# A change to a kernel

A Trainium2 kernel in raw Bass. Each change is traced through the code before it is run; then its result is given, and at the end why.

## The inputs

From the reference program:

~~~python
D_MODEL = 1024
BATCH = 1
SEQ = 256
DEPTH = 2
HEAD_DIM = 64
MEM_LEN = 256
MEM_HEADS = 4
MEM_WIDTH = MEM_HEADS * HEAD_DIM
MIX_WIDTH = D_MODEL
CONV_CH = MIX_WIDTH - MEM_WIDTH
CONV_WIDTH = 31
SWA_Q_HEADS = 12
SWA_KV_HEADS = 4
SWA_GROUP = SWA_Q_HEADS // SWA_KV_HEADS
SWA_Q_WIDTH = SWA_Q_HEADS * HEAD_DIM
SWA_KV_WIDTH = SWA_KV_HEADS * HEAD_DIM
WINDOW = 128
BLOCK = 128
D_FF_DENSE = 2816
N_EXPERTS = 8
TOP_K = 2
D_FF_EXPERT = 3584
N_EVEN = (DEPTH + 1) // 2
N_ODD = DEPTH // 2
RMS_EPS = 1e-6
LN_EPS = 1e-5
ALIBI_MAX_BIAS = 8.0
NEG_INF = -1e30
ROT_DIM = HEAD_DIM // 4
ROPE_THETA = 500000.0
DIL_GROUPS = ((128, 1), (512, 4), (2048, 16))
HEADS_PER_DIL_GROUP = 2
N_HEADS_A = len(DIL_GROUPS) * HEADS_PER_DIL_GROUP
N_HEADS_B = 6
N_HEADS_M = 4
MOBA_BLOCK = 256
MOBA_TOPK = 3
MOBA_Q_CHUNK = 32
N_MEM = 256
D_FF = 4 * D_MODEL
N_BRANCH = 3
WIDTH_A = N_HEADS_A * HEAD_DIM
WIDTH_A_OUT = HEADS_PER_DIL_GROUP * HEAD_DIM
WIDTH_B = N_HEADS_B * HEAD_DIM
def setup_inputs(seed=0):
    out = dict(first_inputs(seed))
    for name, value in second_inputs(seed + 1).items():
        if name != "x":
            out[name + "_2"] = value
    return out
def setup_inputs(seed=0):
    import zlib
    import numpy as np
    out = dict(_drawn_inputs(seed))
    spreads = {}
    factors = {'mem_norm_g': 4.192,
     'mem_k_norm_g': 8.0,
     'cv_memq_norm_g': 8.0,
     'sw_q_norm_g': 3.449,
     'sw_k_norm_g': 3.804,
     'sw_memq_norm_g': 8.0,
     'norm_mix_2': 3.961,
     'norm_mem_2': 8.0}
    for name, (base, spread) in spreads.items():
        noise = np.random.default_rng([zlib.crc32(name.encode()), seed]).standard_normal(out[name].shape)
        drawn = base * np.exp(spread * noise) if base else spread * noise
        out[name] = jnp.asarray(drawn.astype(out[name].dtype))
    for name, factor in factors.items():
        out[name] = (out[name] * factor).astype(out[name].dtype)
    return out
~~~

## The kernel

This version passes the check below. Parts that the changes do not touch are left out, as marked.

~~~python
import numpy as np
import concourse.bass as bass
from concourse import mybir
from contextlib import ExitStack
F32, F32R, I32 = mybir.dt.float32, mybir.dt.float32r, mybir.dt.int32
ACT, ALU, AX = mybir.ActivationFunctionType, mybir.AluOpType, mybir.AxisListType
P = 128
T = 2
S = T * P
D = 1024
KD = D // P
HD = 64
EPS, LN_EPS = 1e-6, 1e-5
# ... lines 14 to 21 stand in the diff
FF2 = 4096
TURN = 8
MAXJOB = 2 * TURN + 2
SLOTS = 4
# ... lines 26 to 28 left out
LOOK = 3
QKV2 = 2560
TILES_SMX = 6
TILES = TILES_SMX + 4
BIG = 3.0e38
FULL = [2, 2, 2, 2]
# ... lines 35 to 39 left out
PER_JOB = dict(p=PANELS_M, g=16, t=8, n=0, h=0, s=0, a=0, r=0, v=0, o=0, u=0, k=0, va=0, vd=2)
PER_TURN = {k: TURN * v for k, v in PER_JOB.items()}
PER_TURN["vd"] = 3 * TURN // 2
# ... lines 43 to 49 stand in the diff
def columns(table):
    at, out = 0, {}
    for name, n in table.items():
# ... lines 53 to 64 left out
    for i, (at, n) in enumerate(plan):
# ... lines 66 to 70 left out
SLOTS_MEM = [(6, 1), (8, 1)]
# ... lines 72 to 76 left out
def pair_stats(stat, i, n):
    lows = stat[:, 96:108] if n > 1 else stat[:, 80 + 4 * (i % 4):84 + 4 * (i % 4)]
# ... lines 79 to 81 left out
def build(nc, d):
    ctx = ExitStack()
    with ctx:
        cursor = [16512]
        def sb(name, shape, dt, at=None):
            size = int(np.prod(shape[1:])) * 4
            if at is None:
                at = cursor[0]
                cursor[0] += (size + 31) // 32 * 32
            return nc.alloc_sbuf_tensor_at(name, shape, dt, offset=at)
        raw = sb("raw", [P, SLOTS, 1024], F32)
        qkT = sb("qkT", [P, 14, S], F32)
# ... lines 94 to 98 left out
        xhi = sb("xhi", [P, KD, S], F32R)
        xlo = sb("xlo", [P, KD, S], F32R)
        region = cursor[0]
# ... lines 102 to 108 left out
        outhi = sb("outhi", [P, T, 512], F32R, region + 45056)
        outlo = sb("outlo", [P, T, 512], F32R, region + 49152)
        z = sb("z", [P, T, QKV2], F32, region)
# ... lines 112 to 122 stand in the diff
        mkv = sb("mkv", [P, T, 512], F32)
        mkT = sb("mkT", [P, 2, S], F32)
        SMX = sb("SMX", [P, TILES_SMX, T, S], F32)
        scratch = SMX[:, :, :, :].rearrange("p a c d -> p (a c d)")
        pt_at = cursor[0]
        sb("PT", [P, 2, 2 * S], F32)
        sg = sb("sg", [P, 2, 512], F32)
        PT = sb("PT2", [P, 2, 2, 2 * S], F32, pt_at)
# ... lines 131 to 133 left out
        zeros = sb("zeros", [P, 1], F32)
        nsink = sb("nsink", [P, 12], F32)
        smx_at = pt_at - TILES_SMX * T * S * 4
        morehi = sb("morehi", [P, EXTRA, 1024], F32R, region)
# ... lines 138 to 145 stand in the diff
        def norm_cols(w, back=0):
            c = 2 * ((w.n["n"] - back) % 4)
            return stat[:, c:c + T]
# ... lines 149 to 167 left out
        def sp(name, a=0, n=None):
            c, m = SM[name]
            return small[:, c + a:c + a + (m if n is None else n)]
# ... lines 171 to 173 left out
        ident = co("ident")
        mask = {k: co(k) for k in ("dist", "win", "dil4", "dil16", "causal")}
        L = [ctx.enter_context(nc.psum_tensor(f"L{i}", [P, 512], F32)) for i in range(4)]
        SC = [ctx.enter_context(nc.psum_tensor(f"SC{i}", [P, 512], F32)) for i in range(2)]
        TB = [ctx.enter_context(nc.psum_tensor(f"TB{i}", [P, 512], F32)) for i in range(2)]
        def sem(name):
            return ctx.enter_context(nc.semaphore(name))
        class Signals:
            def __init__(self, q):
# ... lines 183 to 186 left out
                self.used = sem(q + "used")
# ... lines 188 to 190 left out
                self.tfree = sem(q + "tfree")
                self.nss = sem(q + "nss")
# ... lines 193 to 198 left out
                self.zrdy = sem(q + "zrdy")
# ... lines 200 to 217 left out
        A, B = Signals("a_"), Signals("b_")
        s_deep = [sem(f"s_deep{i}") for i in range(DEEP)]
        s_gf = sem("s_gf")
        s_in = [sem(f"s_in{i}") for i in range(4)]
        s_masks = sem("s_masks")
        s_mem2 = sem("s_mem2")
        s_out = sem("s_out")
# ... lines 225 to 231 stand in the diff
        s_xr = sem("s_xr")
        s_x1 = sem("s_x1")
        s_mean = sem("s_mean")
        s_cen = sem("s_cen")
        s_lsq = sem("s_lsq")
        s_lvar = sem("s_lvar")
        s_dg = sem("s_dg")
        s_rall = sem("s_rall")
        s_lsc = sem("s_lsc")
        s_lhi = sem("s_lhi")
        s_llo = sem("s_llo")
        s_lnp = sem("s_lnp")
# ... lines 244 to 284 left out
        def home(w, p):
# ... lines 286 to 291 left out
            before = p - 1
# ... lines 293 to 300 left out
        class Walk:
# ... lines 302 to 313 left out
            def at(self, kind, plus=0):
                v = self.n[kind] + plus
                return v if self.it is None else self.it * self.per[kind] + v
# ... lines 317 to 326 left out
            def end(self, kinds):
# ... lines 328 to 330 left out
            def mark(self, ins):
                self.n[self.key] += 1
                ins.then_inc(self.chain, 1)
                return self.at(self.key)
            def need(self, value):
                self.e.wait_ge(self.chain, value)
# ... lines 337 to 369 left out
        def _(e):
# ... lines 371 to 378 left out
            e.dma_start(mbuf[:, :, :], d["mem"].rearrange("(t p) n -> p t n", p=P)).then_inc(s_in[3], 16)
# ... lines 380 to 383 left out
            e.wait_ge(A.tdone, 8)
            e.dma_start(mbuf[:, :, :], d["mem2"].rearrange("(t p) n -> p t n", p=P)).then_inc(s_mem2, 16)
            rest = PANELS_A - first
            turns = rest // SLOTS
            with e.Fori(0, turns) as k:
                for i in range(SLOTS):
                    p = first + i
                    e.wait_ge(A.lo, k * SLOTS + (p + 1))
                    e.dma_start(raw[:, p % SLOTS, :], d["w1"][bass.ds(k * SLOTS + p, 1)].rearrange("a p n -> p (a n)")
                                ).then_inc(A.raw[p % SLOTS], 16)
# ... lines 394 to 396 left out
            def expert_panel(expert, panel, slot, split):
                e.wait_ge(A.lo, split)
# ... lines 399 to 413 left out
            def later_panel(i, panel, split):
                e.wait_ge(B.lo, split)
                e.dma_start(raw[:, i, :], d["wm"][bass.ds(panel, 1)].rearrange("a p n -> p (a n)")).then_inc(B.raw[i], 16)
# ... lines 417 to 424 left out
            e.wait_ge(B.zrdy, 2)
            e.dma_start(mbuf[:, 0, :], d["gfin"]).then_inc(s_gf, 16)
# ... lines 427 to 431 left out
        def _(e):
            e.memset(halfneg[:, :], -0.5).then_inc(s_lnp, 1)
            e.wait_ge(s_lnp, 1)
            def power(ready, v, src, n, done):
                e.wait_ge(ready, v)
                e.tensor_tensor(src, src, halfneg[:, 0:1].to_broadcast([P, n]), ALU.pow).then_inc(done, 1)
            def row(w):
                power(w.s.nms, w.at("n", 1), norm_cols(w), T, w.s.nr)
                w.n["n"] += 1
            def heads(w, nh, at=32):
# ... lines 442 to 461 stand in the diff
                                          ALU.mult, ALU.mult)
                ins.then_inc(s_bias, 1)
            row(w)
# ... lines 465 to 482 left out
            R = scratch
# ... lines 484 to 537 left out
        def _(e):
            act = nc.scalar.activation
            def split_to(w, target):
                while w.split < target:
# ... lines 542 to 551 left out
                    hi, _, before = home(w, p)
# ... lines 553 to 555 left out
            def chunk(w, np_, last):
                w.n["p"] += np_
                split_to(w, min(w.n["p"] + LOOK, last))
                w.n["g"] += 1
# ... lines 560 to 574 left out
            def turned_group(w, q, gain, out=None):
                e.wait_ge(w.s.tdone, w.at("t", 1))
                bank = TB[w.n["t"] % 2]
                for kk in range(2):
                    k = 2 * q + kk
                    i = act((xhi if out is None else out)[:, k, :], bank[:, kk * S:(kk + 1) * S], ACT.Copy,
                            scale=1.0 if gain is None else gain(k))
                i.then_inc(w.s.thi, 1)
                w.n["t"] += 1
# ... lines 584 to 591 left out
            def head_squares(w, parts):
                e.wait_ge(*parts[0])
                for src, dst in parts[1]:
                    i = act(dst, src, ACT.Square)
                i.then_inc(w.s.hsq, 1)
                w.n["h"] += 1
            def turned_heads(w, groups):
                for dst, n, scale in groups:
                    e.wait_ge(w.s.tdone, w.at("t", 1))
                    bank = TB[w.n["t"] % 2][:, 0:n * S].rearrange("p (a s) -> p a s", s=S)
                    act(dst[:, :, 0:P], bank[:, :, 0:P], ACT.Copy, scale=scale).then_inc(w.s.thi, 1)
                    w.n["t"] += 1
# ... lines 604 to 612 left out
            def attention(w, pairs, slots, out=output_bank, between=None, parts=False, wide=False):
                plan = score_slots(slots)
                def exps(i, heads=(0, 1)):
# ... lines 616 to 620 left out
                    for x in heads:
                        if n == 1:
                            e.wait_ge(w.s.sfree, w.at("s", plan[i][2] + x + 1 + 4))
                        for t in range(T):
                            c = score_cols(causal, t)
                            s = score_tile(at + x)[:, t, 0:c] if n == 1 else SMX[:, at + 3 * x:at + 3 * x + 3, t, 0:c]
                            ins = act(s, s, ACT.Exp, bias=top[:, 2 * x + t:2 * x + t + 1], scale=-1.0,
                                      accum_out=den[:, 2 * x + t:2 * x + t + 1])
# ... lines 629 to 642 left out
                def pair_out(i):
                    e.wait_ge(w.s.oturn, w.at("o", 1))
                    act(chi[:, pairs[i][3], :], out(w, w.n["o"])[:, S:2 * S], ACT.Copy).then_inc(w.s.ohi, 1)
# ... lines 646 to 651 left out
                def wide_out(i):
                    e.wait_ge(w.s.scaled, w.at("o", 1))
                    act(chi[:, pairs[i][3], :], att[:, w.n["o"] % 2, :], ACT.Copy).then_inc(w.s.ohi, 1)
# ... lines 655 to 683 left out
            e.dma_start(const[:, 0:MASKS], d["const"][:, 0:MASKS]).then_inc(s_in[0], 16)
            e.dma_start(small[:, :], d["small"]).then_inc(s_in[1], 16)
            e.drain().then_inc(A.inv, 2)
# ... lines 687 to 690 left out
            e.wait_ge(s_in[2], 16)
            act(junk[:, 0, :], h[:, 0, :], ACT.Square, accum_out=norm_cols(w)[:, 0:1]).then_inc(w.s.nss, 1)
# ... lines 693 to 695 left out
            act(hn[:, 1, :], h[:, 1, :], ACT.Copy, scale=norm_cols(w, 1)[:, 1:2]).then_inc(s_xr, 1)
            e.wait_ge(s_in[1], 16)
# ... lines 698 to 701 left out
            def sigmoids(c):
                complete(w)
                g = w.n["g"] - 1
                if c >= 1:
                    e.wait_ge(s_ev, c)
                for f in range(2):
# ... lines 708 to 753 stand in the diff
            for q in range(2):
                split_to(w, w.n["p"] + q)
                turned_group(w, q, lambda k: sp("cvf", k, 1))
# ... lines 757 to 759 left out
            for c in range(FF1 // 256):
                chunk(w, 4, last)
                e.wait_ge(s_gr, c + 1)
                act(sg[:, c % 2, :], sg[:, c % 2, :], ACT.Silu).then_inc(s_silu, 1)
# ... lines 764 to 1021 left out
        def _(e):
            v = nc.vector
            def split_to(w, target):
                while w.split < target:
                    p = w.split
                    w.split += 1
                    q = p + 1
                    slots, loaded, first = w.ring
                    slot = (p - first) % len(loaded)
                    if w.lead is not None and p < DEEP:
                        slots, slot = deep, p
                    e.wait_ge(w.s.hi, q if w.it is None else w.it * w.per["p"] + q)
                    hi, lo, _ = home(w, p)
                    v.tensor_tensor(lo, slots[:, slot, :], hi.bitcast(F32), ALU.subtract).then_inc(w.s.lo, 1)
            def chunk(w, np_, last):
                w.n["p"] += np_
                split_to(w, min(w.n["p"] + LOOK, last))
                e.wait_ge(w.s.used, w.at("p", SLOTS))
                e.wait_ge(w.s.free, w.at("g", 2))
                w.n["g"] += 1
                return L[2 * ((w.n["g"] - 1) % 2)], L[2 * ((w.n["g"] - 1) % 2) + 1]
# ... lines 1043 to 1064 left out
            def turned_group(w, q, gain, out=None):
                hi, lo = (xhi, xlo) if out is None else out
                e.wait_ge(w.s.thi, w.at("t", 1))
                bank = TB[w.n["t"] % 2]
                for kk in range(2):
                    k = 2 * q + kk
                    i = v.scalar_tensor_tensor(lo[:, k, :], bank[:, kk * S:(kk + 1) * S],
                                               1.0 if gain is None else gain(k), hi[:, k, :].bitcast(F32),
                                               ALU.mult, ALU.subtract)
                i.then_inc(w.s.tfree, 1)
                w.n["t"] += 1
# ... lines 1076 to 1086 left out
            def head_sums(w, sq, c, n):
                e.wait_ge(w.s.hsq, w.at("h", 1))
                for t in range(T):
                    m = w.mark(v.reduce_sum(stat[:, c + t * n:c + (t + 1) * n],
                                            sq[:, t, :].rearrange("p (a k) -> p a k", k=HD), axis=AX.X))
                w.need(m)
                v.tensor_scalar(stat[:, c:c + T * n], stat[:, c:c + T * n], 1.0 / HD, EPS, ALU.mult, ALU.add
                                ).then_inc(w.s.hms, 1)
                w.n["h"] += 1
            def head_scale(w, rows, c, n, norm_index):
                e.wait_ge(w.s.hr, norm_index + 1)
                for t in range(T):
                    x = rows[:, t, :].rearrange("p (a k) -> p a k", k=HD)
                    r = stat[:, c + t * n:c + (t + 1) * n].unsqueeze(2).to_broadcast([P, n, HD])
                    i = v.tensor_tensor(x, x, r, ALU.mult)
                i.then_inc(w.s.zrdy, 1)
            def turned_heads(w, groups):
                for dst, n, scale in groups:
                    e.wait_ge(w.s.thi, w.at("t", 1))
                    bank = TB[w.n["t"] % 2][:, 0:n * S].rearrange("p (a s) -> p a s", s=S)
                    v.tensor_scalar(dst[:, :, P:S], bank[:, :, P:S], scale, None, ALU.mult).then_inc(w.s.tfree, 1)
                    w.n["t"] += 1
# ... lines 1109 to 1117 left out
            def attention(w, pairs, slots, out=output_bank, scored=None, between=None, parts=False, bank=None, wide=False):
# ... lines 1119 to 1122 left out
                def scores(i, part=None):
# ... lines 1124 to 1126 left out
                    lows, top, _, _ = pair_stats(stat, i, n)
                    if user is not None:
                        e.wait_ge(w.s.rdone, w.at("r", r0 - w.n["r"] + plan[user][2] + 2 * len(pairs[user][0])))
                    for j in range(n) if part is None else (part,):
                        for x in range(2):
                            e.wait_ge(w.s.sdone, w.at("s", x + 1))
                            tile = score_tile(at + x if n == 1 else at + 3 * x + j)
                            for t in range(T):
                                c = score_cols(causal, t)
                                ins = v.tensor_tensor_reduce(
                                    out=tile[:, t, 0:c], in0=bank(w, x)[:, t * S:t * S + c], in1=masks[j](x, t, c),
                                    op0=ALU.add, op1=ALU.min, scale=-1.0, scalar=starts[x],
                                    accum_out=lows[:, 4 * j + 2 * x + t:4 * j + 2 * x + t + 1])
# ... lines 1140 to 1227 left out
            e.drain().then_inc(A.lo, SLOTS)
            e.drain().then_inc(A.free, 2)
            e.drain().then_inc(A.tfree, 2)
# ... lines 1231 to 1236 stand in the diff
            e.wait_ge(s_x1, 16)
            w.link(v.tensor_tensor_reduce(out=junk[:, 1, :], in0=h[:, 1, :], in1=h[:, 1, :], op0=ALU.mult, op1=ALU.add,
                                          scale=1.0, scalar=0.0, accum_out=norm_cols(w)[:, 1:2]))
            mean_square(w)
            split_to(w, 1)
            e.wait_ge(w.s.nr, 1)
            e.wait_ge(s_in[2], 16)
# ... lines 1244 to 1249 stand in the diff
            router = sp("router").rearrange("p (k n) -> p k n", n=NE)
            v.tensor_copy(rr[:, :, 0, :], router).then_inc(s_pre, 1)
            e.wait_ge(s_pre, 5)
            v.tensor_tensor(rr[:, :, 1, :], router, rr[:, :, 0, :].bitcast(F32), ALU.subtract).then_inc(s_pre, 1)
            for q in range(4):
# ... lines 1255 to 1284 stand in the diff
                    i = v.scalar_tensor_tensor(u[:, 2 * c + f, PAD:PAD + S], banks[0][:, f * S:(f + 1) * S],
                                               sp("bglu", 2 * c + f, 1), sg[:, 0, f * S:(f + 1) * S], ALU.add, ALU.mult)
# ... lines 1287 to 1315 stand in the diff
                i = v.tensor_scalar(mkv[:, t, :], banks[t][:, :], norm_cols(w, 1)[:, t:t + 1], None, ALU.mult)
# ... lines 1317 to 1365 stand in the diff
            add_rows(w, banks, 0, s_h)
            w.n["p"] += 2
            for q in range(2):
# ... lines 1369 to 1378 left out
            i.then_inc(s_dg, 1)
            per_token = rall[:, :].unsqueeze(1).to_broadcast([P, 2, S])
            pair = lambda x: x.rearrange("p (a s) -> p a s", s=S)
            for c in range(FF1 // 256):
                banks = chunk(w, 4, last)
                if c == 0:
                    e.wait_ge(s_rall, 2)
# ... lines 1386 to 1389 left out
                e.sem_inc(A.free)
# ... lines 1391 to 1394 left out
                v.tensor_tensor(flo[:, 2 * c:2 * c + 2, :], x.rearrange("p (a s) -> p a s", s=S),
                                fhi[:, 2 * c:2 * c + 2, :].bitcast(F32), ALU.subtract).then_inc(s_frdy, 1)
# ... lines 1397 to 1405 left out
            def evicted(c, banks):
# ... lines 1407 to 1411 left out
                e.sem_inc(A.free)
                e.sem_inc(s_ev)
# ... lines 1414 to 1476 left out
            R = scratch
# ... lines 1478 to 1482 left out
            v.tensor_tensor(stack, co("ident", 0, NE), co("ident", NE, NE), ALU.add)
# ... lines 1484 to 1551 left out
                    i = v.scalar_tensor_tensor(xlo[:, k, :], SC[q % 2][:, a * S:(a + 1) * S], sp("swf", k, 1),
                                               xhi[:, k, :].bitcast(F32), ALU.mult, ALU.subtract)
# ... lines 1554 to 1844 left out
        def _(e):
# ... lines 1846 to 1911 left out
            def warm(n, bank):
                for i in range(n):
                    mm(bank[:, 0:S], ident, const[:, 0:S], start=True, stop=True)
            def turn(w, tiles):
                e.wait_ge(w.s.tfree, w.at("t", 1))
                for c, src in tiles:
                    i = tr(TB[w.n["t"] % 2][:, c:c + P], src, ident)
                i.then_inc(w.s.tdone, 1)
                w.n["t"] += 1
            def turn_group(w, src, q):
                turn(w, [(kk * S + t * P, src[:, t, (2 * q + kk) * P:(2 * q + kk + 1) * P])
                         for kk in range(2) for t in range(T)])
            def turn_rows(w, src, ready):
                e.wait_ge(*ready)
                for q in range(3):
                    turn_group(w, src, q)
                def before(panel):
                    if panel == 1:
                        turn_group(w, src, 3)
                    e.wait_ge(w.s.tfree, w.at("t", max(panel - 1, 0)))
                return before
# ... lines 1933 to 1938 left out
            def late(w, src, ready):
                def before(panel):
# ... lines 1941 to 1961 left out
            def attention(w, pairs, slots, out=output_bank, scored=None, between=None, parts=False, bank=None, wide=False):
                plan = score_slots(slots)
                spare = 2 if bank is not None or not (parts or wide) and scored is None else 4
# ... lines 1965 to 2061 left out
            e.drain().then_inc(A.used, SLOTS)
            e.drain().then_inc(A.rcopy, 2)
            e.drain().then_inc(A.pv, 2)
# ... lines 2065 to 2118 stand in the diff
                for kk in range(2):
                    k = 2 * j + kk
                    for t in range(T):
                        row = slice(t * P, (t + 1) * P)
                        for q, (x, y) in enumerate(((chi, whi), (chi, wlo), (clo, whi))):
                            i = mm(L[2 * ((w.n["g"] + c) % 2) + t][:, :], x[:, k, row], y[:, slot, kk * 512:(kk + 1) * 512],
                                   start=(k == 0 and q == 0), stop=(k == KD - 1 and q == 2))
# ... lines 2126 to 2144 stand in the diff
            e.wait_ge(s_h, 1)
            for q in range(2):
                turn_group(w, h, q)
# ... lines 2148 to 2150 left out
            def spread(panel):
                if panel == 0:
                    e.wait_ge(s_dg, 2)
                    for t in range(T):
                        ins = mm(SC[0][:, t * P:(t + 1) * P], ones, sg[:, 1, t * P:(t + 1) * P], start=True, stop=True)
                    ins.then_inc(s_rall, 1)
            for c in range(FF1 // 256):
                chunk_features(w, before=(rows, spread)[c] if c < 2 else None)
            chunk_tokens(w, fhi, flo, [2] * (FF1 // 256), before=lambda i: e.wait_ge(s_frdy, i + 1))
# ... lines 2160 to 2172 left out
            scores, scored, transposes, values = attention(
                w, [window_pair(p) for p in range(6)] + mem_pairs(8), SLOTS_SWA, wide=True,
                bank=rotated_bank(w.n["g"] + 1))
            def first_scores(panel):
                if panel == 2:
                    e.wait_ge(w.s.tfree, w.at("t", 2))
                    e.wait_ge(A.zrdy, 3)
# ... lines 2180 to 2188 left out
            e.wait_ge(A.zrdy, 4)
            window_head(2)
            window_head(3)
            for i in range(10):
                if i == 3:
                    e.wait_ge(A.zrdy, 5)
# ... lines 2195 to 2219 left out
            def logits(begin, end):
                for k in range(begin, end):
                    mm(SC[0][0:2 * NE, 0:S], rr[:, k].rearrange("p a n -> p (a n)"), xhi[:, k, :],
                       start=(k == 0), stop=False, skip_group_check=True)
                    i = mm(SC[0][0:NE, 0:S], rr[:, k, 0], xlo[:, k, :], start=False, stop=(k == KD - 1),
                           skip_group_check=True)
# ... lines 2226 to 2335 left out
            for l in range(2):
# ... lines 2337 to 2464 left out
                def used(i):
# ... lines 2466 to 2486 left out
                def out_panel(c, j):
                    e.wait_ge(w.s.lo, w.at("p", 1 + SLOTS))
                    banks = L[2 * ((w.n["g"] + c) % 2):2 * ((w.n["g"] + c) % 2) + T]
                    products(banks, xhi, xlo, 2 * j, near, j == 0, False)
                    used(products(banks, xhi, xlo, 2 * j + 1, far, False, j == 3))
# ... lines 2492 to 2542 left out
def constants():
# ... lines 2544 to 2555 left out
    c = dict(
        ident=np.eye(P), tri=(i[:, None] < i[None, :]), ones=np.ones((P, P)), iota=wide(i),
# ... lines 2558 to 2563 left out
    return np.ascontiguousarray(np.concatenate([np.asarray(c[k], np.float32).reshape(P, n) for k, n in CONST.items()], 1))
def kernel(**a):
# ... lines 2566 to 2580 left out
    for l in range(2):
        pa, pb, pm = (chunks_of(a[f"w_proj_{b}_2"][l]) for b in "abm")
        w2 += [chunks_of(a["w_mem_kv_2"][l]), chunks_of(a["w_in_2"][l])]
        for n in range(2):
            parts = [x.reshape(P, 2, 512)[:, :k] for x, k in ((pa[n], 1), (pb[2 * n], 2), (pb[2 * n + 1], 1), (pm[n], 2))]
            w2.append(np.concatenate(parts, 1).reshape(P, 3, 1024).transpose(1, 0, 2))
        w2 += [chunks_of(a["w_out_2"][l])[[0, 1, 4, 5, 2, 3, 6, 7]], chunks_of(a["w_up_2"][l]), chunks_of(a["w_down_2"][l])]
    w2 = np.concatenate(w2)
# ... lines 2589 to 2595 stand in the diff
        sinks=np.broadcast_to(a["sw_sinks"][0].reshape(1, 12), (P, 12)),
        router=a["sw_router"][0].reshape(KD, P, NE).transpose(1, 0, 2).reshape(P, KD * NE),
        norms2=np.concatenate([tiles(a[k][l]) for l in range(2) for k in ("norm_mem_2", "norm_mix_2", "norm_mlp_2")], 1))
# ... lines 2599 to 2608 left out
~~~

## The check

Each version is built for the chip and then run in the instruction-level simulator with its race detector on. The run must end, and the outputs must be finite and agree with the reference within bounds. A version can fail by a data race, a semaphore race, a deadlock, NaN or inf, wrong values, a read of memory that it has not written, or a refusal by the build. The simulator fills memory that was never written with NaN and refuses most reads of bytes that still belong to an earlier tile.

## Change 1, to the kernel above

~~~diff
--- before.py
+++ after.py
@@ -14,8 +14,9 @@
 CONV, TAPS = 768, 31
 FC = CONV // P
 PAD = TAPS - 1
-TAPS_PE = 13
-TAPS_V = TAPS - TAPS_PE
+QT, QC = 4, 32
+STEPS = 8
+SPAN = S + QT * (STEPS - 1)
 FF1 = 2816
 NE, FFE = 8, 3584
 KE = FFE // P
@@ -43,7 +44,7 @@
 W2 = NE * PANELS_M
 MEM_AT = (4, 6, 8, 10)
 PER_LAYER = dict(p=PANELS_B, g=28, t=20, n=2, h=0, s=16, a=6, r=16, v=8, o=6, u=6, k=10, va=0)
-SMALL = dict(mem_g=8, cvn=8, cvf=8, swn=8, swf=8, bglu=12, dww=FC * TAPS, dwb=FC, lng=FC, lnb=FC,
+SMALL = dict(mem_g=8, cvn=8, cvf=8, swn=8, swf=8, bglu=12, dww=FC * STEPS * QT, dwb=FC, lng=FC, lnb=FC,
              memk=1, cvq=1, swmq=1, swq=1, swk=1, sinks=12, router=KD * NE, norms2=48)
 CONST = dict(ident=P, tri=P, ones=P, iota=P, slope=12, low=64,
              dist=2 * S, win=2 * S, dil4=2 * S, dil16=2 * S, causal=2 * S, cosx=T * 16, sinx=T * 16)
@@ -112,11 +113,10 @@
         gates = sb("gates", [P, T, 3 * D], F32, region + 20480)
         chi = sb("chi", [P, KD, S], F32R, region + 45056)
         clo = sb("clo", [P, KD, S], F32R, region + 53248)
-        u = sb("u", [P, FC, PAD + S], F32, region + 20480)
+        u = sb("u", [P, FC, PAD + S + 2], F32, region + 20480)
         cacc = sb("cacc", [P, FC, S], F32, region + 20480 + 6912)
         rall = sb("rall", [P, S], F32, region + 22528)
         upr = sb("upr", [P, 2, 512], F32, region + 23552)
-        spare = sb("spare", [P, D], F32, region + 40704)
         hn_at = cursor[0]
         hn = sb("hn", [P, T, D], F32)
         mbuf = sb("mbuf", [P, T, D], F32)
@@ -138,8 +138,12 @@
         morelo = sb("morelo", [P, EXTRA, 1024], F32R, region + 8192)
         x2hi = sb("x2hi", [P, KD, S], F32R, hn_at)
         x2lo = sb("x2lo", [P, KD, S], F32R, smx_at)
-        diag = [sb(f"diag{k}", [P, TAPS_PE, P], F32, at) for k, at in enumerate(
-            (region + 45056, region + 52224, region + 1024, region + 11264, region + 33536, smx_at))]
+        shifted = [sb(f"shifted{c}", [P, QT, 2, SPAN], F32, at) for c, at in enumerate(
+            (region + 1024, region + 11264, region + 33536))]
+        wst = [sb(f"wst{c}", [P, 2, STEPS, QT, QC], F32, at) for c, at in enumerate(
+            (region + 45056, region + 53248, smx_at))]
+        spare = sb("spare", [P, D], F32, smx_at + 8192)
+        same = sb("same", [P, QC], F32)
         small = sb("small", [P, NSM], F32)
         const = sb("const", [P, NCO], F32)
         stat = sb("stat", [P, 160], F32)
@@ -225,7 +229,9 @@
         s_pre = sem("s_pre")
         s_ev = sem("s_ev")
         s_sig = sem("s_sig")
-        s_diag = sem("s_diag")
+        s_same = sem("s_same")
+        s_wst = sem("s_wst")
+        s_shift = [sem(f"s_shift{c}") for c in range(3)]
         s_tap = sem("s_tap")
         s_conv = sem("s_conv")
         s_ln = sem("s_ln")
@@ -442,20 +448,18 @@
                 power(w.s.hms, w.at("h", 1), stat[:, at:at + T * nh], T * nh, w.s.hr)
                 w.n["h"] += 1
             w = Walk(e, A)
-            def diagonals(c):
-                for i in range(TAPS_PE):
-                    for k in (2 * c, 2 * c + 1):
-                        ins = e.tensor_scalar(diag[k][:, i, :], ident, sp("dww", k * TAPS + TAPS_V + i, 1), 1.0, ALU.mult, ALU.mult)
-                ins.then_inc(s_diag, 1)
+            def tap_tiles(c):
+                e.tensor_tensor(wst[c][:, :, :, :, :].rearrange("p f m g n -> p (f m g) n"),
+                                sp("dww", 2 * c * STEPS * QT, 2 * STEPS * QT).unsqueeze(2).to_broadcast([P, 2 * STEPS * QT, QC]),
+                                same[:, :].unsqueeze(1).to_broadcast([P, 2 * STEPS * QT, QC]), ALU.mult).then_inc(s_wst, 1)
             row(w)
-            e.wait_ge(s_in[0], 16)
-            e.wait_ge(s_in[1], 16)
+            e.wait_ge(s_same, 1)
             for c in range(3):
-                diagonals(c)
+                tap_tiles(c)
             row(w)
             heads(w, 4)
+            power(s_ln, 1, stat[:, 8:8 + T], T, s_lnp)
             heads(w, 4, 48)
-            power(s_ln, 1, stat[:, 8:8 + T], T, s_lnp)
             def sloped(*heads_of):
                 for i in heads_of:
                     ins = e.tensor_scalar(bias[:, i].rearrange("p t s -> p (t s)"), co("dist"), co("slope", i, 1), 1.0,
@@ -708,46 +712,59 @@
                     i = act(sg[:, 0, f * S:(f + 1) * S], L[2 * (g % 2) + 1][:, f * S:(f + 1) * S], ACT.Sigmoid,
                             bias=sp("bglu", FC + 2 * c + f, 1))
                 i.then_inc(s_sig, 1)
-            chunk(w, 4, last)
-            sigmoids(0)
-            for c in (1, 2):
-                chunk(w, 4, last)
-                sigmoids(c)
-                if c == 1:
-                    e.wait_ge(s_in[3], 16)
-                    for t in range(T):
-                        i = act((mkv[:, :, :].rearrange("p t n -> p (t n)"), spare[:, :])[t], mbuf[:, t, :], ACT.Square,
-                                accum_out=norm_cols(w)[:, t:t + 1])
-                    i.then_inc(w.s.nss, 1)
-                    w.n["n"] += 1
-            w.n["p"] += 2
-            w.n["g"] += 1
-            head_squares(w, ((s_ev, 4), [(z[:, :, 0:256], PT[:, 0, 0, :].rearrange("p (t n) -> p t n", t=T))]))
-            e.wait_ge(w.s.used, w.at("p", SLOTS))
-            for q in range(4):
-                turned_group(w, q, lambda k: sp("mem_g", k, 1))
-                split_to(w, min(w.n["p"] + 3 + q, w.n["p"] + 4))
-            chunk(w, 4, last)
-            head_squares(w, ((s_ev, 5), [(mkv[:, :, 0:256], PT[:, 0, 1, :].rearrange("p (t n) -> p t n", t=T))]))
-            turned_heads(w, [(qkT[:, 0:2, :], 2, sp("cvq"))])
-            turned_heads(w, [(mkT, 2, sp("memk"))])
-            for c in range(3):
-                e.wait_ge(s_cen, c + 1)
-                act(u[:, 2 * c:2 * c + 2, 0:S], cacc[:, 2 * c:2 * c + 2, :], ACT.Square).then_inc(s_lsq, 1)
+            def shifts(c):
+                e.wait_ge(s_ev, c + 1)
+                for j in range(QT):
+                    for g in range(QT):
+                        e.dma_start(shifted[c][j * QC:(j + 1) * QC, g, :, :],
+                                    u[g * QC:(g + 1) * QC, 2 * c:2 * c + 2, j:j + SPAN]).then_inc(s_shift[c], 16)
             def silus(c):
                 e.wait_ge(s_lsc, c + 1)
                 for k in (2 * c, 2 * c + 1):
                     act(chi[:, k, :], cacc[:, k, :], ACT.Silu, scale=sp("lng", k, 1), bias=sp("lnb", k, 1))
                     i = act(cacc[:, k, :], cacc[:, k, :], ACT.Silu, scale=sp("lng", k, 1), bias=sp("lnb", k, 1))
                 i.then_inc(s_lhi, 1)
+            chunk(w, 4, last)
+            sigmoids(0)
+            chunk(w, 4, last)
+            shifts(0)
+            sigmoids(1)
+            e.wait_ge(s_in[3], 16)
+            for t in range(T):
+                i = act((mkv[:, :, :].rearrange("p t n -> p (t n)"), spare[:, :])[t], mbuf[:, t, :], ACT.Square,
+                        accum_out=norm_cols(w)[:, t:t + 1])
+            i.then_inc(w.s.nss, 1)
+            w.n["n"] += 1
+            chunk(w, 4, last)
+            shifts(1)
+            sigmoids(2)
+            w.n["p"] += 2
+            w.n["g"] += 1
+            shifts(2)
+            head_squares(w, ((s_ev, 4), [(z[:, :, 0:256], PT[:, 0, 0, :].rearrange("p (t n) -> p t n", t=T))]))
+            e.wait_ge(w.s.used, w.at("p", SLOTS))
+            split_to(w, w.n["p"] + 2)
+            for q in range(4):
+                turned_group(w, q, lambda k: sp("mem_g", k, 1))
+                if q == 1:
+                    split_to(w, w.n["p"] + 4)
+            turned_heads(w, [(qkT[:, 0:2, :], 2, sp("cvq"))])
+            w.n["p"] += 4
+            w.n["g"] += 1
+            for c in range(3):
+                e.wait_ge(s_cen, c + 1)
+                act(u[:, 2 * c:2 * c + 2, 0:S], cacc[:, 2 * c:2 * c + 2, :], ACT.Square).then_inc(s_lsq, 1)
+            split_to(w, w.n["p"] + 2)
+            silus(0)
+            silus(1)
+            head_squares(w, ((s_ev, 5), [(mkv[:, :, 0:256], PT[:, 0, 1, :].rearrange("p (t n) -> p t n", t=T))]))
+            silus(2)
+            split_to(w, w.n["p"] + 3)
+            turned_heads(w, [(mkT, 2, sp("memk"))])
+            split_to(w, w.n["p"] + 4)
             def between(s):
-                if s < 0:
-                    silus(0)
-                elif s == 0:
-                    silus(1)
-                    silus(2)
-                else:
-                    split_to(w, w.n["p"] + min(2 * s + 2, 8))
+                if s >= 0:
+                    split_to(w, w.n["p"] + min(2 * s + 5, 8))
             attention(w, [(1, False, None, 6 + i) for i in range(2)], SLOTS_MEM, lone_output, between)
             w.n["p"] += 8
             w.n["g"] += 2
@@ -1231,6 +1248,7 @@
             e.drain().then_inc(A.sfree, 4)
             e.drain().then_inc(A.ofree, 2)
             e.drain().then_inc(A.den, 2)
+            v.memset(u[:, :, PAD + S:PAD + S + 2], 0.0)
             v.memset(u[:, :, 0:PAD], 0.0).then_inc(s_pre, 1)
             v.memset(zeros[:, :], 0.0)
             last = PANELS_A
@@ -1244,6 +1262,7 @@
             v.tensor_scalar(hn[:, 0, :], h[:, 0, :], norm_cols(w, 1)[:, 0:1], None, ALU.mult).then_inc(s_xr, 1)
             e.wait_ge(s_in[0], 16)
             e.wait_ge(s_in[1], 16)
+            v.reduce_sum(same[:, :], ident.rearrange("p (j n) -> p n j", n=QC), axis=AX.X).then_inc(s_same, 1)
             v.tensor_scalar(nsink[:, :], sp("sinks"), -1.0, None, ALU.mult)
             for name in ("cvq", "swq", "swmq"):
                 v.tensor_scalar(sp(name), sp(name), HD ** -0.5, None, ALU.mult).then_inc(s_pre, 1)
@@ -1255,30 +1274,6 @@
                 turned_group(w, q, lambda k: sp("cvn", k, 1))
                 if q < 2:
                     split_to(w, q + 2)
-            marks, ends = [None, None], [None] * 3
-            w.taps = 0
-            def taps(n):
-                for i in range(w.taps, w.taps + n):
-                    c, tap, f = i // (2 * TAPS_V), i // 2 % TAPS_V, i % 2
-                    k = 2 * c + f
-                    tapw = sp("dww", k * TAPS + tap, 1)
-                    if tap == 0:
-                        ins = v.tensor_scalar(cacc[:, k, :], u[:, k, 0:S], tapw, sp("dwb", k, 1), ALU.mult, ALU.add)
-                    else:
-                        w.need(marks[f])
-                        ins = v.scalar_tensor_tensor(cacc[:, k, :], u[:, k, tap:tap + S], tapw, cacc[:, k, :],
-                                                     ALU.mult, ALU.add)
-                    marks[f] = w.mark(ins)
-                    if tap == TAPS_V - 1:
-                        ends[c] = marks[f]
-                w.taps += n
-            def tapped_chunk(n):
-                w.n["p"] += 4
-                for i in range(4):
-                    split_to(w, w.n["p"] + LOOK - 3 + i)
-                    taps(n)
-                w.n["p"] -= 4
-                return chunk(w, 4, last)
             def glu(c, banks):
                 e.wait_ge(s_sig, c + 1)
                 for f in range(2):
@@ -1287,29 +1282,51 @@
                 w.link(i)
                 e.sem_inc(A.free)
                 e.sem_inc(s_ev)
-            def add_taps(c):
-                e.wait_ge(s_tap, c + 1)
-                w.need(ends[c])
-                v.tensor_tensor(cacc[:, 2 * c:2 * c + 2, :], SC[c % 2][:, :].rearrange("p (a s) -> p a s", s=S),
-                                cacc[:, 2 * c:2 * c + 2, :], ALU.add).then_inc(s_conv, 1)
-            glu(0, tapped_chunk(0))
-            glu(1, tapped_chunk(4))
-            taps(2 * TAPS_V - 16)
+            def convolved(c):
+                e.wait_ge(s_tap, QT * (c + 1))
+                for f in range(2):
+                    k = 2 * c + f
+                    i = v.tensor_scalar(cacc[:, k, :], SC[c % 2][:, f * S:(f + 1) * S], sp("dwb", k, 1), None, ALU.add)
+                i.then_inc(s_conv, 1)
+            def lows(c):
+                e.wait_ge(s_lhi, c + 1)
+                v.tensor_tensor(clo[:, 2 * c:2 * c + 2, :], cacc[:, 2 * c:2 * c + 2, :],
+                                chi[:, 2 * c:2 * c + 2, :].bitcast(F32), ALU.subtract).then_inc(s_llo, 1)
+            for c in range(3):
+                glu(c, chunk(w, 4, last))
             mean_square(w)
-            add_taps(0)
-            glu(2, tapped_chunk(3))
-            taps(8)
             banks = settled(w, 2)
             for t in range(T):
                 w.link(v.tensor_copy(z[:, t, 0:256], banks[t][:, 0:256]))
             e.sem_inc(A.free)
             e.sem_inc(s_ev)
+            split_to(w, w.n["p"] + 2)
+            head_sums(w, PT[:, 0, 0, :].rearrange("p (t n) -> p t n", t=T), 32, 4)
+            convolved(0)
+            head_scale(w, z[:, :, 0:256], 32, 4, 0)
             for q in range(4):
                 turned_group(w, q, lambda k: sp("mem_g", k, 1))
-                split_to(w, min(w.n["p"] + 2 + q, w.n["p"] + 4))
-                if q == 2:
-                    taps(2)
-            taps(14)
+                if q == 1:
+                    split_to(w, w.n["p"] + 4)
+                    convolved(1)
+            convolved(2)
+            turned_heads(w, [(qkT[:, 0:2, :], 2, sp("cvq"))])
+            e.wait_ge(s_mean, 1)
+            for c in range(3):
+                v.scalar_tensor_tensor(cacc[:, 2 * c:2 * c + 2, :], SC[1][:, 0:S].unsqueeze(1).to_broadcast([P, 2, S]),
+                                       -1.0 / CONV, cacc[:, 2 * c:2 * c + 2, :], ALU.mult, ALU.add).then_inc(s_cen, 1)
+            split_to(w, w.n["p"] + 6)
+            e.wait_ge(s_lvar, 1)
+            v.tensor_scalar(stat[:, 8:8 + T], SC[0][:, S:S + T], 1.0 / CONV, LN_EPS, ALU.mult, ALU.add).then_inc(s_ln, 1)
+            e.wait_ge(s_lnp, 2)
+            for t in range(T):
+                i = v.tensor_scalar(sg[:, 0, t * P:(t + 1) * P], ident, stat[:, 8 + t:9 + t], None, ALU.mult)
+            i.then_inc(s_dg, 1)
+            e.wait_ge(s_rall, 1)
+            for c in range(3):
+                v.tensor_tensor(cacc[:, 2 * c:2 * c + 2, :], cacc[:, 2 * c:2 * c + 2, :],
+                                SC[0][:, 0:S].unsqueeze(1).to_broadcast([P, 2, S]), ALU.mult).then_inc(s_lsc, 1)
+            lows(0)
             banks = settled(w, 4)
             e.wait_ge(w.s.nr, 2)
             for t in range(T):
@@ -1317,49 +1334,19 @@
             w.link(i)
             e.sem_inc(A.free)
             e.sem_inc(s_ev)
-            head_sums(w, PT[:, 0, 0, :].rearrange("p (t n) -> p t n", t=T), 32, 4)
-            taps(6)
-            head_scale(w, z[:, :, 0:256], 32, 4, 0)
+            lows(1)
             head_sums(w, PT[:, 0, 1, :].rearrange("p (t n) -> p t n", t=T), 48, 4)
-            split_to(w, w.n["p"] + LOOK)
-            taps(4)
+            lows(2)
             head_scale(w, mkv[:, :, 0:256], 48, 4, 1)
-            taps(6)
-            add_taps(1)
-            turned_heads(w, [(qkT[:, 0:2, :], 2, sp("cvq"))])
-            taps(12)
+            split_to(w, w.n["p"] + 3)
             turned_heads(w, [(mkT, 2, sp("memk"))])
-            taps(6 * TAPS_V - w.taps)
-            add_taps(2)
-            e.wait_ge(s_mean, 1)
-            for c in range(3):
-                v.scalar_tensor_tensor(cacc[:, 2 * c:2 * c + 2, :], TB[0][:, 0:S].unsqueeze(1).to_broadcast([P, 2, S]),
-                                       -1.0 / CONV, cacc[:, 2 * c:2 * c + 2, :], ALU.mult, ALU.add).then_inc(s_cen, 1)
+            split_to(w, w.n["p"] + 4)
             memory = [([plain], False, [BIG, BIG], False, 6 + i) for i in range(2)]
             attention(w, memory, SLOTS_MEM, scored=0)
-            e.wait_ge(s_lvar, 1)
-            v.tensor_scalar(stat[:, 8:8 + T], TB[1][:, S:S + T], 1.0 / CONV, LN_EPS, ALU.mult, ALU.add).then_inc(s_ln, 1)
-            e.wait_ge(s_lnp, 2)
-            for t in range(T):
-                i = v.tensor_scalar(sg[:, 0, t * P:(t + 1) * P], ident, stat[:, 8 + t:9 + t], None, ALU.mult)
-            i.then_inc(s_dg, 1)
             attention(w, memory, SLOTS_MEM, scored=1)
-            e.wait_ge(s_rall, 1)
-            for c in range(3):
-                v.tensor_tensor(cacc[:, 2 * c:2 * c + 2, :], cacc[:, 2 * c:2 * c + 2, :],
-                                TB[1][:, 0:S].unsqueeze(1).to_broadcast([P, 2, S]), ALU.mult).then_inc(s_lsc, 1)
-            def lows(c):
-                e.wait_ge(s_lhi, c + 1)
-                v.tensor_tensor(clo[:, 2 * c:2 * c + 2, :], cacc[:, 2 * c:2 * c + 2, :],
-                                chi[:, 2 * c:2 * c + 2, :].bitcast(F32), ALU.subtract).then_inc(s_llo, 1)
             def between(s):
-                if s == 0:
-                    lows(0)
-                elif s == 1:
-                    lows(1)
-                    lows(2)
-                else:
-                    split_to(w, w.n["p"] + 2 * s)
+                if s >= 1:
+                    split_to(w, w.n["p"] + min(2 * s + 3, 8))
             attention(w, memory, SLOTS_MEM, lone_output, None, between)
             split_to(w, w.n["p"] + 8)
             banks = settled(w, 6)
@@ -2065,54 +2052,56 @@
             w = Walk(e, A)
             e.wait_ge(s_in[0], 16)
             warm(3, SC[0])
-            def taps(c, begin, end):
-                e.wait_ge(s_ev, c + 1)
-                e.wait_ge(s_diag, c + 1)
+            def convolution(c):
+                e.wait_ge(s_shift[c], 16 * QT * QT)
+                e.wait_ge(s_wst, c + 1)
                 if c >= 2:
                     e.wait_ge(s_conv, c - 1)
-                for n in range(begin, end):
-                    f, i = n // TAPS_PE, n % TAPS_PE
-                    tap = TAPS_V + i
-                    ins = mm(SC[c % 2][:, f * S:(f + 1) * S], diag[2 * c + f][:, i, :], u[:, 2 * c + f, tap:tap + S],
-                             start=(i == 0), stop=(i == TAPS_PE - 1))
-                if end == 2 * TAPS_PE:
-                    ins.then_inc(s_tap, 1)
+                for f in range(2):
+                    for m in range(STEPS):
+                        for g in range(QT):
+                            ins = mm(SC[c % 2][g * QC:(g + 1) * QC, f * S:(f + 1) * S], wst[c][:, f, m, g, :],
+                                     shifted[c][:, g, f, QT * m:QT * m + S], start=(m == 0), stop=(m == STEPS - 1),
+                                     skip_group_check=True)
+                            if f == 1 and m == STEPS - 1:
+                                ins.then_inc(s_tap, 1)
             chunk_features(w, before=turn_rows(w, hn, (s_xr, 2)))
             chunk_features(w)
-            taps(0, 0, 2 * TAPS_PE)
             chunk_features(w)
             chunk_tokens(w, xhi, xlo, [4, 4], width=256, pitch=256)
-            chunk_tokens(w, xhi, xlo, FULL, before=turn_rows(w, mbuf, (s_in[3], 16)))
-            taps(1, 0, 2 * TAPS_PE)
+            convolution(0)
+            e.wait_ge(s_in[3], 16)
+            turn_group(w, mbuf, 0)
+            turn_group(w, mbuf, 1)
+            convolution(1)
+            turn_group(w, mbuf, 2)
+            turn_group(w, mbuf, 3)
+            convolution(2)
             e.wait_ge(A.zrdy, 1)
             turn(w, [(c * S + t * P, z[:, t, c * P:(c + 1) * P]) for c in range(2) for t in range(T)])
-            taps(2, 0, TAPS_PE)
-            e.wait_ge(A.zrdy, 2)
-            turn(w, [(c * S + t * P, mkv[:, t, c * P:(c + 1) * P]) for c in range(2) for t in range(T)])
-            taps(2, TAPS_PE, 2 * TAPS_PE)
-            e.wait_ge(w.s.tfree, w.at("t", 2))
             ones = co("ones")
             memory = mem_pairs(0)
-            e.wait_ge(s_conv, 2)
-            for k in range(FC):
-                if k == 4:
+            def layer_norm(panel):
+                if panel == 1:
                     e.wait_ge(s_conv, 3)
-                ins = mm(TB[0][:, 0:S], ones, cacc[:, k, :], start=(k == 0), stop=(k == FC - 1))
-            ins.then_inc(s_mean, 1)
-            attention(w, memory, SLOTS_MEM, scored=0)
-            for c in range(3):
-                e.wait_ge(s_lsq, c + 1)
-                for k in (2 * c, 2 * c + 1):
+                    for k in range(FC):
+                        ins = mm(SC[1][:, 0:S], ones, cacc[:, k, :], start=(k == 0), stop=(k == FC - 1))
+                    ins.then_inc(s_mean, 1)
+                elif panel == 2:
+                    for c in range(3):
+                        e.wait_ge(s_lsq, c + 1)
+                        for k in (2 * c, 2 * c + 1):
+                            for t in range(T):
+                                ins = mm(SC[0][:, S + t:S + t + 1], u[:, k, t * P:(t + 1) * P], ones[:, 0:1],
+                                         start=(k == 0 and t == 0), stop=(k == FC - 1 and t == T - 1), skip_group_check=True)
+                    ins.then_inc(s_lvar, 1)
+                elif panel == 3:
+                    e.wait_ge(w.s.tfree, w.at("t", 1))
+                    e.wait_ge(s_dg, 1)
                     for t in range(T):
-                        ins = mm(TB[1][:, S + t:S + t + 1], u[:, k, t * P:(t + 1) * P], ones[:, 0:1],
-                                 start=(k == 0 and t == 0), stop=(k == FC - 1 and t == T - 1), skip_group_check=True)
-            ins.then_inc(s_lvar, 1)
-            attention(w, memory, SLOTS_MEM, scored=1)
-            e.wait_ge(s_dg, 1)
-            for t in range(T):
-                ins = mm(TB[1][:, t * P:(t + 1) * P], ones, sg[:, 0, t * P:(t + 1) * P], start=True, stop=True)
-            ins.then_inc(s_rall, 1)
-            warm(4, TB[0])
+                        ins = mm(SC[0][:, t * P:(t + 1) * P], ones, sg[:, 0, t * P:(t + 1) * P], start=True, stop=True)
+                    ins.then_inc(s_rall, 1)
+            chunk_tokens(w, xhi, xlo, FULL, before=layer_norm)
             def out_panel(c, j):
                 e.wait_ge(w.s.lo, w.at("p", 1 + SLOTS))
                 slot = w.n["p"] % SLOTS
@@ -2126,19 +2115,20 @@
                 i.then_inc(w.s.used, 1)
                 w.n["p"] += 1
             def out_panels(s):
-                if s == 0:
-                    e.wait_ge(s_lsc, 3)
-                elif s == 1:
-                    for j in range(2):
-                        e.wait_ge(s_llo, j + 1)
-                        out_panel(0, j)
-                elif s == 2:
-                    e.wait_ge(s_llo, 3)
-                    out_panel(0, 2)
-                else:
-                    out_panel(1, 0)
+                if s == 1:
+                    out_panel(1, 1)
+            for j in range(3):
+                e.wait_ge(s_llo, j + 1)
+                out_panel(0, j)
+                if j == 1:
+                    e.wait_ge(A.zrdy, 2)
+                    turn(w, [(c * S + t * P, mkv[:, t, c * P:(c + 1) * P]) for c in range(2) for t in range(T)])
+            e.wait_ge(w.s.tfree, w.at("t", 2))
+            e.wait_ge(s_lsc, 3)
+            attention(w, memory, SLOTS_MEM, scored=0)
+            out_panel(1, 0)
+            attention(w, memory, SLOTS_MEM, scored=1)
             placed = attention(w, memory, SLOTS_MEM, lone_output, None, out_panels)
-            out_panel(1, 1)
             placed(1)
             out_panel(0, 3)
             out_panel(1, 2)
@@ -2589,7 +2579,8 @@
     parts = dict(
         mem_g=tiles(a["mem_norm_g"]), cvn=tiles(a["cv_attn_norm_g"][0]), cvf=tiles(a["cv_ffn_norm_g"][0]),
         swn=tiles(a["sw_attn_norm_g"][0]), swf=tiles(a["sw_ffn_norm_g"][0]), bglu=tiles(a["cv_b_glu"][0]),
-        dww=a["cv_dw_w"][0].reshape(TAPS, FC, P).transpose(2, 1, 0).reshape(P, FC * TAPS),
+        dww=np.concatenate([a["cv_dw_w"][0], np.zeros((STEPS * QT - TAPS, CONV), np.float32)]).reshape(
+            STEPS, QT, FC, QT, QC).transpose(1, 4, 2, 0, 3).reshape(P, FC * STEPS * QT),
         dwb=tiles(a["cv_dw_b"][0]), lng=tiles(a["cv_ln_g"][0]), lnb=tiles(a["cv_ln_b"][0]),
         memk=two(a["mem_k_norm_g"]), cvq=two(a["cv_memq_norm_g"][0]), swmq=two(a["sw_memq_norm_g"][0]),
         swq=two(a["sw_q_norm_g"][0]), swk=two(a["sw_k_norm_g"][0]),
~~~

### Trace

1. Hunks in order.
- Constants: TAPS_PE/TAPS_V go; QT=4, QC=32, STEPS=8, SPAN=256+28=284.
- SMALL: `dww` grows from 186 to 192 columns.
- Buffers: `u` widens to 288 columns; `diag` goes; `shifted`, `wst` and `same` arrive; `spare` moves into SMX.
- Semaphores: s_diag goes; s_same, s_wst and s_shift[3] arrive.
- GpSimd: `tap_tiles` replaces the diagonals; `power(s_ln…)` moves between the two `heads`.
- ScalarE: 48 SBUF-to-SBUF DMAs; split_to, silus and squares are reordered.
- VectorE: tail memset and `same`; the taps leave; `convolved` is added; the layer norm moves from TB to SC, ahead of attention.
- TensorE: `convolution` into SC in four column tiles, `layer_norm` inside the memory chunk, out_panels earlier.
- Host: `dww` is padded and permuted.

2. Do the overlays collide? `u` is 6·288·4 = 6912 bytes and ends exactly where `cacc` starts (region+27392); `cacc` ends at 33536. Each `shifted` is 4·2·284·4 = 9088 bytes: 1024..10112, 11264..20352, 33536..42624. The live columns of `z` are 0..1024 and 10240..11264, so they stay clear. Each `wst` is 8192 bytes: wst0 is `chi`, wst1 is `clo`, wst2 is SMX 0..8192. `spare` takes SMX 8192..12288, the rest of SMX. Time must separate wst from chi/clo; step 8 takes that. The home of `deep` is left out. Cursor growth is 128 bytes.

3. Is the convolution the same sum? Partition (j,n') of `shifted` at column x holds u[32g+n', j+x]. The matmul reads `QT * m:QT * m + S`, so the tap is 4m+j, 0 to 31. `same` sums ident over four blocks: 1 where p%32 = n. `wst[p,f,m,g,n]` takes dww column 64c+32f+4m+g. The host reshapes to (m,j,FC,g,n) and transposes (1,4,2,0,3) to (j,n),(FC,m,g). These agree, and tap 31 has weight zero. Tap 31 at s=255 reads u column 286, and the DMA reads up to 3+284 = 287. Both are zeroed by `v.memset(u[:, :, PAD + S:PAD + S + 2], 0.0)`, so no NaN meets the zero weight.

4. Is that memset ordered before the DMA? It carries no increment, but the next memset increments s_pre. VectorE waits `s_pre, 5`: 1 + 3 scalings + 1 router copy, so all five are needed. The Trainium skill, on PSUM, calls the VectorE queue strict FIFO, so the earlier memset precedes. `glu` then links before `s_ev`, which `shifts` awaits. Ordered.

5. DMA count: 16 DMAs per c, 16 each, 256 on its own semaphore; PE waits `16 * QT * QT` = 256. The DMA page warns about a partial count on a shared semaphore; here the wait takes the full total, so no partial count can satisfy it. Shapes [32,2,284] match on both sides, with partitions in dim 0.

6. GpSimd operands: [P,64,32] all in SBUF, legal. `small` is ordered through s_same, which VectorE raises after waiting s_in[0] and s_in[1]. The first `row` needs only nms 1, earlier on VectorE. Then heads(32), power(s_ln), heads(48): VectorE raises hms 1, s_ln, hms 2 in that order, so the move matches.

7. PSUM accumulation: for f, m, g, each g writes its own 32-partition quadrant, start at m=0. By the PSUM page a start clears one bank × the quadrants written, so the four interleaved groups are independent. Does f=1's start damage f=0? Its groups are complete by then and only bits clear. s_tap rises four per c and is awaited at 4, 8, 12. c=2 reuses SC[0] after `s_conv` ≥ 1, after VectorE read c=0.

8. Layer norm banks. The mean goes to SC[1] after s_conv 3, so c=1 has been read. The variance goes to SC[0] columns 256 and 257 with one start; t=1 finds clear bits and overwrites. The spread writes SC[0] 0:256 after s_dg, behind VectorE's read of the variance. Attention's scores follow `s_lsc, 3`, the last SC[0] read. Squares overwrite `u` after s_cen, which follows s_tap and s_shift. The silus write chi, and lows write clo, after the same chain, so wst0 and wst1 are dead. Scores into SMX come later still.

9. Do the panels of xhi/xlo have their waits, with turn_rows gone from `mbuf`? Turns: hn 4, memory 4, z the ninth. The z turn (n=8) awaits tfree 9; with 2 at the start that is 7 groups freed, hence memory groups 0 to 2 for panels 0 to 2. Panel 3 awaits tfree at n+1 = 10, eight groups. Correct. Overwriting xhi awaits used 14+4 = 18, all 14 earlier panels.

10. Deadlock, first part. ACT: `shifts(0)` needs glu(0), which needs sigmoids(0), already issued. VectorE's lo 16 needs hi 16, which ACT does after its squares of s_ev 4. convolved(0) needs PE convolution(0), free of later VectorE work. PE memory turn 2 (n=6) awaits tfree 7, VectorE's group 0; convolved(1) follows group 1, while PE issued convolution(1) before turn 2. No cycle.

11. Middle. ACT hi 18 and 19 reuse slots of panels 14 and 15, which PE consumes before panel index 2 asks for s_lsq; ACT issues the squares before `split_to(w, w.n["p"] + 2)`. VectorE's `w.n["p"] + 6` from 14 is also 20. lvar, s_lnp 2, s_dg, s_rall and s_lsc follow. PE then ends panel 3, settled(4) passes, s_ev reaches 5, and ACT, past silus(0) and silus(1), squares. VectorE's lows(1) needs lhi 2, issued before that square. Closed.

12. End. out_panel(0,0): p=18 awaits lo 23, i.e. 19 panels; 20 exist. (0,2) needs 21, split before turned_heads on both sides; (1,0) needs 22, split before attention. (1,1) needs 23: ACT at s=0 splits to 18+5, VectorE at s=1 to 18+5. The call sites of `between` are left out, but the removed PE s==1 already awaited s_llo 2, which VectorE's between(1) supplied from ACT's s==0 silus. Same dependency direction. Panel order 00,01,02,10,11,03,12 is unchanged. ACT's p: 12+2+4+8 = 26, as before.

13. L banks: out c=0 uses parity 1, last read for z, covered by zrdy 1; c=1 uses the memory chunk's banks, covered by zrdy 2 before (1,0). `mbuf` is reloaded at tdone 8; ACT's squares lie behind nss, VectorE's mean_square and tfree 7, so they are done.

14. No fault found. The riskiest access is the shift DMA's read of `u` against later squares, closed by `e.wait_ge(s_shift[c], 16 * QT * QT)` and the chain to s_cen. Remaining doubt: unprinted `deep`, attention internals and the semaphore total. The forecast is that it passes.

Verdict before the run: it passes the check (chance of passing: 85 in 100).

### Result

The version passed the check. It also gave the right result on a Trainium2 chip.

## Why change 1 passed

A near version deadlocked:

~~~text
DeadlockException: Deadlock detected!
simulate(): machine quiescent with 32 timeline(s) still parked — deadlock:
  core 0 I-14131: parked on SemWait { wait: SyncWait { sync_type: semaphore, id: 104, ant_name: Some("a_hi"), wait_mode: sem_ge_imm, wait_value: Some(23), wait_reg: None }, receive_overhead_ns: 7 }
  core 0 I-21465: parked on SemWait { wait: SyncWait { sync_type: semaphore, id: 105, ant_name: Some("a_lo"), wait_mode: sem_ge_imm, wait_value: Some(27), wait_reg: None }, receive_overhead_ns: 29 }
[cut]
~~~

From that version to this one:

~~~diff
--- before.py
+++ after.py
@@ -764,6 +764,6 @@
             split_to(w, w.n["p"] + 4)
             def between(s):
-                if s >= 1:
-                    split_to(w, w.n["p"] + min(2 * s + 3, 8))
+                if s >= 0:
+                    split_to(w, w.n["p"] + min(2 * s + 5, 8))
             attention(w, [(1, False, None, 6 + i) for i in range(2)], SLOTS_MEM, lone_output, between)
             w.n["p"] += 8
~~~

The place that could most easily break is the panel-split lookahead inside memory attention. ScalarE enters it with 22 panels split (`split_to(w, w.n["p"] + 4)` at p = 18). PE's new `out_panel(1, 1)` at s = 1 has p = 22 and waits `w.at("p", 1 + SLOTS)`: `a_lo` 27, which is 23 panels after the initial 4. VectorE supplies it in its own `between(1)`, 18 + 5 = 23, after waiting `a_hi` 23.

ScalarE's `if s >= 0:` with `min(2 * s + 5, 8)` makes panel 23 at s = 0, one step before VectorE needs it. ScalarE's bound at s equals VectorE's `2 * s + 3` at s + 1, so ScalarE stays a step ahead.

The near version used `2 * s + 3` from s = 1 on ScalarE, so panel 23 came only in its own s = 1. Its message fits exactly: I-14131 waits `a_hi` 23 (VectorE's split, by the code) and I-21465 waits `a_lo` 27 (PE's `out_panel(1, 1)`). ScalarE's entry is cut; likely it was parked before its `between(1)` on work queued behind those two. The `between` call sites are left out. The rule, that a producer's split must be issued before any of its waits that depends on work the consumer has queued behind its wait for that panel, comes from the code and the message.

The trace in hindsight. The forecast was right. Step 12 decided it: "ACT at s=0 splits to 18+5, VectorE at s=1 to 18+5" is the lead the near version lacked. It rested on left-out `between` call sites, bridged by the old `s_llo` dependency. Step 14 named the shift DMA's read as riskiest; the near version points to step 12's place instead.

Step 3 is false in "the DMA reads up to 3+284 = 287": the slice ends before 287, so the last column read is 3 + 283 = 286. The zeroed columns 286 and 287 still cover it.

Step 14's doubts about `deep` and attention internals are settled for the simulator by the pass, and the chip run gave the right result.

To carry over. When panel consumption is moved into attention callbacks, write each engine's split total per callback step, and check that ScalarE's `hi` total is reached a step before VectorE waits for it to make the `lo` total that PE awaits.
